# A change to a kernel

A Trainium2 kernel in raw Bass. Each change is traced through the code before it is run; then its result is given, and at the end why.

## The inputs

From the reference program:

~~~python
D_MODEL = 1024
BATCH = 1
SEQ = 512
DEPTH = 1
CHUNK = 64
N_META = 16
Q_BLOCK = 128
HEAD_DIM = 64
N_HEADS_FOX = 8
N_HEADS_SB = 8
WIDTH_FOX = N_HEADS_FOX * HEAD_DIM
WIDTH_SB = N_HEADS_SB * HEAD_DIM
D_FF = 2816
CONV_WIDTH = 3
EPS = 1e-6
SPLIT_SIZES = (WIDTH_FOX, WIDTH_FOX, WIDTH_FOX, N_HEADS_FOX,
               WIDTH_SB, WIDTH_SB, WIDTH_SB, D_MODEL, D_MODEL)
PROJ_WIDTH = sum(SPLIT_SIZES)
SPLIT_POINTS = tuple(sum(SPLIT_SIZES[:i + 1]) for i in range(len(SPLIT_SIZES) - 1))
GRID_W = 64
ATTN_HEADS = 8
ATTN_KV_HEADS = 2
ATTN_HEAD_DIM = 64
ATTN_WIDTH = ATTN_HEADS * ATTN_HEAD_DIM
KV_WIDTH = ATTN_KV_HEADS * ATTN_HEAD_DIM
ROPE_THETA = 10000.0
MLSTM_HEADS = 4
MLSTM_HEAD_DIM = 128
MLSTM_WIDTH = MLSTM_HEADS * MLSTM_HEAD_DIM
MLSTM_CHUNK = 64
CONV_WIDTH_2 = 5
N_GATES = 4 * MLSTM_HEADS
FORGET_BIAS_LO = 3.0
FORGET_BIAS_HI = 6.0
MIX_WIDTH = ATTN_WIDTH + MLSTM_WIDTH
IN_PROJ_WIDTH = ATTN_WIDTH + 2 * KV_WIDTH + 4 * MLSTM_WIDTH + N_GATES
def setup_inputs(seed=0):
    out = dict(first_inputs(seed))
    for name, value in second_inputs(seed + 1).items():
        if name != "x":
            out[name + "_2"] = value
    return out
def setup_inputs(seed=0):
    import zlib
    import numpy as np
    out = dict(_drawn_inputs(seed))
    spreads = {}
    factors = {'conv_b': 3.401,
     'b_ada_2': 2.848,
     'norm_mix_g_2': 8.0,
     'q_norm_g_2': 8.0,
     'k_norm_g_2': 8.0,
     'conv_b_2': 200.0,
     'mlstm_norm_g_2': 32.52,
     'norm_ffn_g_2': 6.052,
     'final_norm_g_2': 22.935}
    for name, (base, spread) in spreads.items():
        noise = np.random.default_rng([zlib.crc32(name.encode()), seed]).standard_normal(out[name].shape)
        drawn = base * np.exp(spread * noise) if base else spread * noise
        out[name] = jnp.asarray(drawn.astype(out[name].dtype))
    for name, factor in factors.items():
        out[name] = (out[name] * factor).astype(out[name].dtype)
    return out
~~~

## The kernel

This version passes the check below. Parts that the changes do not touch are left out, as marked.

~~~python
from contextlib import ExitStack
import numpy as np
import concourse.bass as bass
from concourse import mybir
F = mybir.dt.float32
R = mybir.dt.float32r
ALU = mybir.AluOpType
ACT = mybir.ActivationFunctionType
AX = mybir.AxisListType
P = 128
T1 = 528
Q0 = 12
TQ = T1 - Q0
T2 = 512
# ... lines 15 to 26 left out
CON_PARTS = (("id", 128), ("o1024", 1), ("o128", 1), ("one", 1), ("b_gt", 128), ("b_lt", 128),
             ("b_s", 128), ("b_tos", 128), ("perm", 128), ("b_s32", 32), ("hsel", 2), ("eps", 1),
# ... lines 29 to 34 left out
NCON = _at
# ... lines 36 to 127 left out
NORM_N = (T1, TQ, TQ, T2, T2, T2, T2)
# ... lines 129 to 149 left out
SEMS = (
    "w_hi", "w_lo", "half", "cst", "sq", "sum", "col", "eps", "pow", "spr", "rst", "xs", "xh", "xl",
# ... lines 152 to 162 left out
    "mm_o2", "ev_o2", "o2_s", "mm_w2a", "ev_w2a", "row_t",
# ... lines 164 to 176 left out
def build(nc, W, XT, VECS, CONS, ROPE, OUT):
    with ExitStack() as ctx:
        S = {n: ctx.enter_context(nc.semaphore(n)) for n in SEMS + DMA_SEMS}
# ... lines 180 to 188 left out
        con = sb(ctx, [P, NCON])
# ... lines 190 to 204 left out
        rst = sb(ctx, [P, T1])
# ... lines 206 to 227 left out
        ma = sb(b1, [P, 8, TQ])
        gt = [sb(b1, [P, TQ]) for _ in range(4)]
# ... lines 230 to 234 left out
        acc = [rst[:, 0:512], sq[0][:, 0:512], None, None]
        s_sb.close()
        s_b.close()
        mh = sb(s_m1, [P, 8, TQ], R, side="right")
        ml = sb(s_m1, [P, 8, TQ], R, side="right")
# ... lines 240 to 242 left out
        x2h = sb(s_f, [P, 8, TQ], R)
        x2l = sb(s_f, [P, 8, TQ], R)
        mo = sb(s_f, [P, 8, TQ])
# ... lines 246 to 253 left out
        uc = [sb(s_u, [P, TQ]) for _ in range(2)]
# ... lines 255 to 270 left out
        pm = [sb(b2, [P, T2]) for _ in range(2)] + [rst[:, 0:T2]]
# ... lines 272 to 284 left out
        sig = sb(b2, [P, 4, T2])
# ... lines 286 to 295 left out
        srow = sig[0:2, 0, :]
# ... lines 297 to 301 left out
        cv = [rst[:, 0:T2 + 4], tmp[1][:, 0:T2 + 4]]
        r_sq = [sq[0][:, 0:T2], sq[1][:, 0:T2], sig[:, 1, :]]
# ... lines 304 to 333 left out
        gc = rst[:, 0:T2]
# ... lines 335 to 343 left out
        def bank(b, n, rows=slice(0, P), off=0):
            return psf[rows, 512 * b + off:512 * b + off + n]
# ... lines 346 to 356 left out
        def C(name, rows=P):
            a, b = CON[name]
            return con[0:rows, a:b]
# ... lines 360 to 367 left out
        def norm_acc(i):
            return (tmp[1] if i in (2, 4) else rst)[:, 0:NORM_N[i]]
# ... lines 370 to 377 left out
        def _(sp_):
# ... lines 379 to 404 left out
            sp_.dma_start(con[:, :], CONS).then_inc(S["d_con"], 16)
# ... lines 406 to 431 left out
        def _(po):
            def rstd(i, n):
                po.wait_ge(S["eps"], i + 1)
# ... lines 435 to 454 left out
        def _(pe):
# ... lines 456 to 505 left out
            def norm_sums(i, b, off=0):
                n = NORM_N[i]
                pe.wait_ge(S["sum"], SUM0[i + 1])
                col_stat(norm_acc(i), n, b, True, C("o1024")[:, 0:1], off).then_inc(S["col"], 1)
            def norm_sum_of(i, b, k, off=0):
                n = NORM_N[i]
                pe.wait_ge(S["sq"], 8 * i + k + 1)
                col_stat(sq[k % 2][:, 0:n], n, b, k == 0, C("o1024")[:, 0:1], off).then_inc(S["col"], 1)
            def norm_total(i, b):
                n, ones = NORM_N[i], C("o1024").to_broadcast([P, P])
# ... lines 516 to 524 left out
            def norm_spread(i, b):
                pe.wait_ge(S["pow"], i + 1)
                col_spread(b, NORM_N[i], rcol).then_inc(S["spr"], 2 if i == 4 else 1)
# ... lines 528 to 681 left out
            HQ = (TQ // 2, TQ // 2)
# ... lines 683 to 834 left out
            pe.wait_ge(S["eps"], 2)
# ... lines 836 to 850 left out
            for q in range(2):
# ... lines 852 to 854 left out
                if q == 0:
                    pe.wait_ge(S["pow"], 3)
                    spread_aside(TQ).then_inc(S["spr"], 2)
# ... lines 858 to 917 left out
            pe.wait_ge(S["eps"], 4)
# ... lines 919 to 1012 left out
            def beside_attention(f, part):
                nonlocal w
                if part == 0:
# ... lines 1016 to 1021 left out
                    elif f <= 6:
                        pe.wait_ge(S["ev_o2"], f - 2)
# ... lines 1024 to 1277 left out
                for k in range(4):
                    wh, wl = (x[:, at + 128 * k:at + 128 * k + 128] for x in (wfh, wfl))
                    pe.matmul(out, wh, xh[:, k, :], start=(k == 0 and b in (0, 1)), stop=False, skip_group_check=True)
                    pe.matmul(out, wh, xl[:, k, :], start=False, stop=False, skip_group_check=True)
                    ins = pe.matmul(out, wl, xh[:, k, :], start=False, stop=(k == 3), skip_group_check=True)
                ins.then_inc(S["mm_gu"], 1)
            for f in range(NFAST):
                for b in range(7):
                    fast_product(f, b)
            def free_gu(b):
                if b == 0:
                    pe.wait_ge(S["gu_c"], 2 * NFAST - 2)
                if b == 4:
                    pe.wait_ge(S["gu_c"], 2 * NFAST)
            def turn_out(ks, ts):
                for t in ts:
                    for k in ks:
                        ins = pe.transpose(bank(2 * t + k // 4, 128, off=128 * (k % 4)), xg[:, k, 128 * t:128 * t + 128],
                                           C("id"))
                ins.then_inc(S["spr"], 1)
            def turn_beside(g, c):
                if g == 1 and c == 5:
                    pe.wait_ge(S["xs"], XG0 + 4)
                    turn_out(range(4), (0, 1))
            down(1, "down2", dh2, dl2, free_gu, turn_beside)
            norm_sums(6, 3, 384)
            norm_sum_of(6, 3, 6, 384)
            norm_sum_of(6, 3, 7, 384)
            turn_out(range(4), (2, 3))
            pe.wait_ge(S["xs"], XG0 + 8)
            turn_out(range(4, 8), (0, 2))
            turn_out(range(4, 8), (3,))
# ... lines 1310 to 1316 stand in the diff
                if n >= len(ORDER):
                    return
                width = W_AT[ORDER[n]][1]
                if n >= 2:
                    ac.wait_ge(S[USED[ORDER[n - 2]][0]], USED[ORDER[n - 2]][1])
                ac.wait_ge(S[f"d_w{n % 2}"], 16 * (n // 2 + 1))
                o = W_OFF.get(n, 0)
                ac.activation(whi[:, n % 2, o:o + width], wraw[:, n % 2, 0:width], ACT.Copy).then_inc(S["w_hi"], 1)
            def split_part(n, z):
                if z == 0:
                    ac.wait_ge(S[USED[ORDER[n - 2]][0]], USED[ORDER[n - 2]][1])
                    ac.wait_ge(S[f"d_w{n % 2}"], 16 * (n // 2 + 1))
                ac.activation(part_of(whi, n, z), part_of(wraw, n, z), ACT.Copy).then_inc(S["w_hi"], 1)
            def square(i, k, src, split_src=False):
                n, d = NORM_N[i], DIRECT[i]
                if len(d) == 8:
                    if k >= 2:
                        ac.wait_ge(S["col"], COL0[i] + k - 1)
                elif k == 0:
                    ac.activation(norm_acc(i), src, ACT.Square).then_inc(S["sq"], 1)
                    return
                elif k >= 3 and k - 2 in d:
                    ac.wait_ge(S["col"], COL0[i] + 2 + d.index(k - 2))
                elif k >= 3:
                    ac.wait_ge(S["sum"], SUM0[i] + k - 2)
                out = sq[k % 2][:, 0:n]
                ac.activation(halves(out) if split_src else out, src, ACT.Square).then_inc(S["sq"], 1)
            def eps(i, b, off=0):
                a, z = CON["eps"]
                nc_ = (NORM_N[i] + 127) // 128
                ac.wait_ge(S["col"], COL0[i + 1])
                ac.activation(rcol[:, 0:nc_], bank(b, nc_, off=off), ACT.Identity, bias=con[:, a:z]).then_inc(S["eps"], 1)
# ... lines 1349 to 1355 stand in the diff
            def spread_aside(i):
                n = NORM_N[i]
                ac.wait_ge(S["spr"], i + 1)
                ac.activation(rst[:, 0:512].rearrange("p (b n) -> p b n", b=4), ps[:, 0:4, 264:392], ACT.Copy)
                ac.activation(rst[:, 512:n], bank(3, n - 512, off=392), ACT.Copy).then_inc(S["rst"], 1)
            def apply_norm(a, n, shift, xh, k0=0, k1=8):
                for k in range(k0, k1):
                    ac.wait_ge(S["xs"], XS0[a] + k + 1)
                    if shift is None:
                        ac.activation(xh[:, k, 0:n], tmp[k % 2][:, 0:n], ACT.Copy).then_inc(S["xh"], 1)
                    else:
                        ac.activation(xh[:, k, 0:n], tmp[k % 2][:, 0:n], ACT.Identity, bias=shift(k)).then_inc(S["xh"], 1)
            for k in range(8):
                ac.dma_start(h[:, k, :], XT[k]).then_inc(S[f"d_h{k}"], 16)
            for k in range(8):
                if k % 2 == 0:
                    c = slice(256 * k, 256 * k + 512)
                    ac.wait_ge(S[FIRST_W[k // 2]], 16)
                    ac.activation(whi[:, 0, c], wraw[:, 0, c], ACT.Copy).then_inc(S["w_hi"], 1)
                if k == 0:
                    ac.wait_ge(S["d_vec"], 16)
                ac.wait_ge(S[f"d_h{k}"], 16)
                ac.activation(xuh[:, k, :], h[:, k, :], ACT.Copy, scale=V("g0", k)).then_inc(S["xh"], 1)
            square(0, 0, h[:, 0, :])
            square(0, 1, h[:, 1, :])
            split(1)
            for k in range(2, 8):
                square(0, k, h[:, k, :])
            ac.wait_ge(S["d_con"], 16)
            eps(0, 7, 264)
            spread_aside(0)
            ac.activation(ct[:, :], con[:, 0:T1], ACT.Copy, scale=0.0).then_inc(S["cst"], 1)
# ... lines 1388 to 1401 left out
            def evac_qk(g):
# ... lines 1403 to 1405 left out
                ac.activation(halves(qkb[:, g - 8, :]), pair(2, 264), ACT.Copy, scale=0.125 if g < 12 else 1.0
# ... lines 1407 to 1417 left out
            ac.activation(halves(cf), ps[0:8, 4:6, 0:264], ACT.Identity, bias=V("bf")[0:8, :]).then_inc(S["f_a"], 1)
            ac.preload_act_table_set(EXPLN)
# ... lines 1420 to 1423 left out
            ac.activation(cs, cs, ACT.Exp, scale=-1.0).then_inc(S["f_a"], 1)
            ac.wait_ge(S["f_a"], 3)
            ac.activation(cu, cs, ACT.Ln, bias=1.0).then_inc(S["f_a"], 1)
# ... lines 1427 to 1433 left out
            def fox_exp(n):
# ... lines 1435 to 1438 left out
                if n < 2:
                    ac.activation(b[:, :, :].rearrange("p a n -> p (a n)")[:, 0:T1], bank(4, T1), ACT.Exp,
                                  bias=fxmn[:, n:n + 1], scale=-1.0, accum_out=fxrs[:, n:n + 1]).then_inc(S["fx_ex"], 1)
                else:
                    L = 128 * ((n - 2) % 4) + 128
                    for x in range(2):
                        c = 2 * n + x
                        ac.activation(b[:, x, 0:L], bank(4 + x, L), ACT.Exp, bias=fxmn[:, c:c + 1], scale=-1.0,
# ... lines 1447 to 1453 left out
            def fox_normalise(n):
                L, c = (512, n) if n < 2 else (128 * ((n - 2) % 4) + 128, 2 * n)
                ac.wait_ge(S["fx_ri"], n + 1)
                ac.activation(fxb[n % 2][:, 0, 0:L], fxb[n % 2][:, 0, 0:L], ACT.Copy, scale=fxri[:, c:c + 1]
# ... lines 1458 to 1486 left out
            def sb_sigmoids(n):
# ... lines 1488 to 1497 left out
                ac.activation(dst[1], src, ACT.Sigmoid, scale=-1.0).then_inc(S["k_sg"], 1)
# ... lines 1499 to 1517 left out
            def fill_b(f):
                kind, n = FILL_B[f]
                if kind == "gate":
                    if n >= 4:
                        ac.wait_ge(S["ev_y"] if n < 12 else S["g_sum"], n - 3 if n < 12 else n - 11)
                    ac.wait_ge(S["mm_gate"], n + 1)
                    ac.activation(halves(gt[n % 4][:, :]), pair(0 if f < 20 else (2, 4, 6)[(f - 20) % 3], TQ // 2),
                                  ACT.Sigmoid).then_inc(S["ev_gate"], 1)
                elif n >= 8:
                    ac.wait_ge(S["g_sum"], n - 7)
                    ac.activation(mh[:, n - 8, :], ma[:, n - 8, :], ACT.Copy).then_inc(S["m_hi"], 1)
            for n in range(20):
                if n % 2 == 0:
                    split(AT["ga", 0] + n // 2 + 1)
                if n < 18:
                    sb_sigmoids(n)
                if n < 19:
                    fill_b(n)
                if n >= 2:
                    sb_out(n - 2)
                if 1 <= n <= 18:
                    sb_turned(n - 1)
                if n >= 17:
                    ob_high(n - 17)
            ob_high(3)
            fill_b(19)
            for f in range(20, 32):
                if f % 2 == 0:
                    split(AT["ga", 0] + f // 2 + 1)
                fill_b(f)
            def split_up1():
                n = AT["up", 1]
                ac.wait_ge(S["mm_wout"], 6)
                ac.wait_ge(S[f"d_w{n % 2}"], 16 * (n // 2 + 1))
                ac.activation(u1h, wraw[:, n % 2, 0:CH], ACT.Copy).then_inc(S["w_hi"], 1)
            for c in range(4):
                split(AT["wout", c] + 1)
# ... lines 1555 to 1561 stand in the diff
                    if j % 2:
                        ac.wait_ge(S["mm_wout"], j + 1)
                        ac.activation(halves(mo[:, j, 0:TQ]), pair(2, TQ // 2), ACT.Copy).then_inc(S["ev_wo_a"], 1)
                        ac.wait_ge(S["ev_wo_a"], (j + 1) // 2)
                    else:
                        ac.wait_ge(S["ev_wo_d"], j // 2 + 1)
                    if j < 7:
                        square(1, j, mo[:, j, 0:TQ])
            root(1, 4)
            ac.activation(shr[:, :, 0], modc[:, 0:8], ACT.Copy).then_inc(S["cst"], 1)
            for k in range(8):
                ac.wait_ge(S["rs_b"], k + 1)
                ac.activation(x2h[:, k, :], h[:, k, Q0:T1], ACT.Copy, scale=V("g2", k)).then_inc(S["xh"], 1)
                square(2, k, h[:, k, Q0:T1])
            split(AT["up", 2])
            eps(2, 7, 264)
            spread_aside(2)
            def narrow(d, v, ah, src, made):
                if v >= 4:
                    ac.wait_ge(S["mm_dn"], dn_used(d, v - 4))
                if d == 1 and v < 4:
                    ac.wait_ge(S["mm_gu"], fast_done(NFAST - 1, 2))
                ac.wait_ge(S[made], 22 if v in (2, 3) and d == 0 else v % 22 + 1)
                ac.activation(ah[v % 4][:, :], src[:, v % 22, :], ACT.Copy).then_inc(S["an_hi"], 1)
            for i in range(22):
                if i > 2:
                    split(AT["up", i] + 1)
                if i == 21:
                    narrow(0, 0, dh1, aF, "up_a")
                    narrow(0, 1, dh1, aF, "up_a")
                if i == 1:
                    split(AT["up", 3])
                ac.wait_ge(S["up_u"], 6 * i + 3)
                ac.activation(uu[0][:, :], uu[0][:, :], ACT.Gelu_apprx_tanh).then_inc(S["up_gl"], 1)
            for c in range(22):
                split(AT["down", c] + 1)
                for v in (2 * c + 2, 2 * c + 3):
# ... lines 1599 to 1605 stand in the diff
                            ac.wait_ge(S["mm_dn"], dn_count(0, 0, 10, b))
                            ac.activation(mo[:, b, 0:T2], bank(b, T2), ACT.Copy).then_inc(S["ev_dn_a"], 1)
                            ac.wait_ge(S["ev_dn_a"], (b + 1) // 2)
                        else:
                            ac.wait_ge(S["ev_dn_d"], b // 2 + 1)
                        square(3, b, mo[:, b, 0:T2])
                if c == 21:
                    for b in range(4, 8):
                        ac.wait_ge(S["mm_dn"], dn_count(0, 1, 10, b - 4))
                        square(3, b, bank(b, T2))
                        if b % 2:
                            ac.activation(mo[:, b, 0:T2], bank(b, T2), ACT.Copy).then_inc(S["ev_dn_a"], 1)
            split_part(AT["kq", 0], 0)
            root(3, 0)
            for k in range(8):
                ac.wait_ge(S["rs_b"], 8 + k + 1)
                ac.activation(xmh[:, k, :], X(k), ACT.Copy, scale=gm1[:, k:k + 1]).then_inc(S["xh"], 1)
                square(4, k, X(k))
                if k == 3:
                    split_part(AT["kq", 0], 1)
            eps(4, 7)
            ac.wait_ge(S["mm_q2"], 5)
            ac.activation(srow, bank(5, T2, slice(0, 2)), ACT.Copy).then_inc(S["ev_q2"], 1)
            spread(4, 7)
            ac.wait_ge(S["mm_q2"], 6)
            ac.activation(bcol[:, :], bank(6, 4), ACT.Copy).then_inc(S["ev_q2"], 1)
            def evac_q(n):
                if n == 4:
                    ac.wait_ge(S["mm_q2"], n + 4)
                    ac.activation(qk2[:, QT[n], :], bank(QB[n], T2), ACT.Copy).then_inc(S["ev_q2"], 1)
                    return
                c = (2, 0, 1, 3)[n]
# ... lines 1638 to 1640 left out
                ac.activation(qk2[:, QT[n], :], qk2[:, QT[n], :], ACT.Identity, bias=bcol[:, c:c + 1]).then_inc(S["ev_q2"], 1)
# ... lines 1642 to 1646 left out
            def rope_eps(n):
                a, z = CON["eps"]
                ac.wait_ge(S["r_col"], n + 1)
                ac.activation(rcq[:, 8 * n:8 * n + 8], bank(6, 8, off=8 * n), ACT.Identity, bias=con[:, a:z]
# ... lines 1651 to 1653 left out
                    ac.wait_ge(S["mm_v5"], 5 + t if c == 0 else 10 + 2 * t)
                    ac.activation(v2[:, t, 322 * c:322 * c + 322], bank(t if c == 0 else (13 + t) % 2, 322), ACT.Copy
                                  ).then_inc(S["ev_v5_a"], 1)
            def gqa_exp(u):
                p, t = divmod(u, 4)
                ac.wait_ge(S["gq_mx"], 2 * u + 2)
                for x in range(2):
                    c, r = 2 * u + x, 8 + 8 * p + 2 * t + x
                    if u >= 2:
                        ac.wait_ge(S["gq_tr"], c - 3)
                    ac.activation(gqb[u % 2][:, x, :], bank(score_banks(u) + x, T2), ACT.Exp, bias=gqmn[:, c:c + 1],
                                  scale=rcq[:, r:r + 1], accum_out=gqrs[:, c:c + 1]).then_inc(S["gq_ex"], 1)
            def gqa_turned(u):
                if u >= 2:
                    ac.wait_ge(S["gq_pv"], u - 1)
                ac.wait_ge(S["gq_tr"], 2 * u + 1)
                ac.activation(gqt[u % 2][:, 0, :], bank(6, T2), ACT.Copy).then_inc(S["gq_pa"], 1)
            def gqa_normalise(u):
                ac.wait_ge(S["gq_ri"], u + 1)
                ac.activation(gqb[u % 2][:, 0, :], gqb[u % 2][:, 0, :], ACT.Copy, scale=gqri[:, 2 * u:2 * u + 1]
                              ).then_inc(S["gq_na"], 1)
            def beside_attention(f):
                if f == 0:
                    ac.wait_ge(S["mm_gt"], 1)
                    ac.wait_ge(S["r_col"], 5)
                    ac.wait_ge(S["r_y"], 15)
                    ac.activation(G, bank(0, T2), ACT.Identity, bias=V("gb")).then_inc(S["gt_a"], 1)
                    ac.wait_ge(S["gt_a"], 1)
                    ac.activation(Gt, G, ACT.Abs).then_inc(S["gt_a"], 1)
                    ac.wait_ge(S["gt_a"], 2)
                    ac.activation(Gt, Gt, ACT.Exp, scale=-1.0).then_inc(S["gt_a"], 1)
                    ac.wait_ge(S["gt_a"], 3)
# ... lines 1686 to 1692 stand in the diff
                        ac.wait_ge(S["cv_u"], 5 * j - 5)
                    else:
                        ac.wait_ge(S["cv_z"], 2)
                    ac.wait_ge(S["mm_cv"], j + 1)
                    ac.activation(cv[j % 2][:, 2:2 + T2], bank(f % 2, T2), ACT.Copy).then_inc(S["cv_c"], 1)
                else:
                    evac_v5(1, f - 13)
            def conv_silu(ks):
                for k in ks:
                    ac.wait_ge(S["cv_u"], 5 * k + 5)
                    ac.activation(qkm[:, k, :], qkm[:, k, :], ACT.Silu).then_inc(S["cv_s"], 1)
            def prep(hd, piece):
                if piece < 4:
                    if hd == 1 and piece == 0:
                        ac.wait_ge(S["mm_v5"], 16)
                    if hd >= 2:
                        ac.wait_ge(S["ml_p"], 8 * (hd - 1))
                    ac.wait_ge(S["ml_s"], 4 * hd + piece + 1)
                    ac.activation(S_[hd % 2][:, piece, :], bank(0 if hd else (4, 5, 3, 4)[piece], T2), ACT.Copy,
                                  scale=P ** -0.5).then_inc(S["ev_s"], 1)
                else:
                    e = 2 * hd + piece - 4
                    if e >= 3:
                        ac.wait_ge(S["ml_d"], 4 * e - 8)
                        ac.wait_ge(S["ml_e"], 4 * e - 8)
                    ac.wait_ge(S["ml_b"], e + 1)
                    ac.activation(mb[e % 3][:, :], bank(5 if e == 1 else 2, T2), ACT.Copy, scale=-1.0
                                  ).then_inc(S["ev_b"], 1)
            for n in (0, 1):
                evac_q(n)
                rope_square(n)
            apply_norm(2, T2, lambda k: modc[:, k:k + 1], hnh, 0, 3)
# ... lines 1725 to 1735 left out
            ac.preload_act_table_set(EXPLN)
# ... lines 1737 to 1745 left out
            for u in range(17):
                if u >= 1:
                    beside_attention(u - 1)
                if u == 13:
                    split(gq_split(u))
                if u < 15:
                    gqa_exp(u + 1)
                if gq_split(u) is not None and u != 13:
                    split(gq_split(u))
                if u == 2:
                    for d in range(2):
                        ac.activation(mrow[d][:, :], con[:, 0:T2], ACT.Copy, scale=0.0).then_inc(S["mr_hi"], 1)
                if u == 6:
                    for d in range(2):
                        ac.wait_ge(S["row_t"], 4 * d + 3)
                        ac.wait_ge(S["mr_hi"], 2)
                        ac.activation(mrow[d][0:4, :], rowt[3 * d + 1][:, :], ACT.Copy).then_inc(S["mr_hi"], 1)
                if u < 16:
                    gqa_turned(u)
                if u < 15:
                    gqa_normalise(u + 1)
                if u >= 4 and u % 4 == 0:
                    p = u // 4 - 1
                    ac.wait_ge(S["gq_pv"], 4 * p + 4)
                    ac.activation(yah[:, p, :], bank(7, T2), ACT.Copy).then_inc(S["o_hi"], 1)
                if u == 8:
                    ac.wait_ge(S["gt_d"], 6)
                    ac.wait_ge(S["mr_lo"], 2)
                    ac.activation(ncol[:, :].rearrange("p (d h i) -> p d i h", d=2, h=4),
                                  bank(1, 32, off=32).rearrange("p (d i h) -> p d i h", d=2, h=4), ACT.Exp, scale=-1.0
                                  ).then_inc(S["gt_a"], 5)
                if u == 14:
# ... lines 1778 to 1783 stand in the diff
                    split(AT["wo2a", 0])
                if u == 16:
                    beside_attention(16)
            def weigh(u):
                hd, d, q, i = units[u]
                a0, a1 = span(d, i)
                x, m = pm[u % 3], mb[(2 * hd + d) % 3]
                r0, r1 = (a0 + 128, a1) if d == 0 else (a0, a1 - 128)
                if u >= 3:
                    ac.wait_ge(S["ml_n"], u - 2)
                if u % 4 == 0:
                    ac.wait_ge(S["ev_b"], 2 * hd + d + 1)
                if r0 < r1:
                    c = 16 * d + 4 * i + hd
                    ac.activation(x[:, r0 - a0:r1 - a0], m[:, r0:r1], ACT.Exp, bias=gcol[:, c:c + 1])
                ac.wait_ge(S["ml_d"], u + 1)
                ac.activation(x[:, 128 * i - a0:128 * i - a0 + 128], dg[u % 2][:, :], ACT.Exp).then_inc(S["ml_e"], 1)
            def tail(hd, phase):
                if phase == 0:
                    ac.wait_ge(S["tl_h"], 5 * hd + 3)
                    ac.activation(rb[1][:, :], hm[hd % 2][:, :], ACT.Square).then_inc(S["tl_sq"], 1)
                if phase == 1:
                    a, z = CON["eps"]
                    ac.wait_ge(S["tl_h"], 5 * hd + 4)
                    ac.activation(scol[:, 0:4], scol[:, 0:4], ACT.Identity, bias=con[:, a:z], scale=1 / 128
                                  ).then_inc(S["tl_q"], 1)
                if phase == 6:
                    ac.wait_ge(S["tl_y"], hd + 1)
                    ac.activation(yh[:, hd, :], rb[0][:, :], ACT.Copy).then_inc(S["y_hi"], 1)
            def beside():
                for c in range(4):
                    split(AT["wo2a", c] + 1)
# ... lines 1816 to 1839 left out
            def input_high(j):
# ... lines 1841 to 1845 left out
                ac.activation(xfh[:, j, :], X(j), ACT.Copy, scale=gm2[:, j:j + 1]).then_inc(S["xh"], 1)
# ... lines 1847 to 1858 left out
            eps(5, 7)
# ... lines 1860 to 1863 left out
            for k in range(8):
                s_ = modc[:, 24 + k:25 + k]
                ac.wait_ge(S["xs"], XS0[3] + k + 1)
                if k < 4:
                    ac.activation(b11h[:, k, :], z11[:, k, :], ACT.Identity, bias=s_)
                    ac.activation(b12h[:, k, :], z12[:, k, :], ACT.Identity, bias=s_).then_inc(S["xh"], 1)
                else:
                    ac.activation(b2xh[:, k - 4, :], z_[:, k, :], ACT.Identity, bias=s_).then_inc(S["xh"], 1)
# ... lines 1872 to 1898 left out
            ac.activation(gs[0], gs[0], ACT.Silu, bias=fcol[:, 0:1]).then_inc(S["gu_s"], 1)
# ... lines 1900 to 1938 left out
            for c in range(22):
# ... lines 1940 to 1943 left out
                if c % 11 == 10:
                    for m in range(4):
# ... lines 1946 to 1948 left out
                        ac.activation(xg[:, b, :], X(b), ACT.Copy, scale=V("fg", b)).then_inc(S["xs"], 1)
            eps(6, 3, 384)
            ac.wait_ge(S["an_lo"], 88)
            ac.wait_ge(S["pow"], 7)
            for t in range(4):
                ac.wait_ge(S["spr"], TURNED[2 * t])
                ac.activation(aG[:, 2 * t, :], bank(2 * t, 512), ACT.Copy, scale=rcol[:, t:t + 1]).then_inc(S["ev_dn_a"], 1)
        @block.vector
        def _(dv):
# ... lines 1958 to 1965 left out
            def add(i, k):
                n = NORM_N[i]
# ... lines 1968 to 1975 left out
            def norm_tiles(a, norm, n, src, gain, shift, xh, xl, k0=0, k1=8):
# ... lines 1977 to 1985 left out
                dv.wait_ge(S["rst"], norm + 1)
                for k in range(k0, k1):
                    if k >= 2:
                        dv.wait_ge(S["xl"], XH0[a] + k - 1)
                    dv.scalar_tensor_tensor(out=tmp[k % 2][:, 0:n], in0=src(k), scalar=gain(k), in1=rst[:, 0:n],
# ... lines 1991 to 2009 left out
            def evac_qk(g):
                dv.wait_ge(S["mm_qk"], g + 1)
                if g < 8:
                    dv.scalar_tensor_tensor(out=halves(qka[:, g, :]), in0=pair((2, 0, 4, 6)[g % 4], 264),
                                            scalar=-0.125 if g < 4 else 1.0, in1=halves(rst[:, :]), op0=ALU.mult,
# ... lines 2015 to 2026 left out
            dv.wait_ge(S["rst"], 1)
# ... lines 2028 to 2059 left out
            def fox_normalise(n):
# ... lines 2061 to 2063 left out
                dv.reciprocal(fxri[:, c:c + k], fxrs[:, c:c + k]).then_inc(S["fx_ri"], 1)
# ... lines 2065 to 2153 left out
            def fill_b(f):
                kind, n = FILL_B[f]
                if kind == "y":
                    k, g, src = n % 8, gt[n % 4], pair(0 if f < 20 else (2, 4, 6)[(f - 20) % 3], TQ // 2)
# ... lines 2158 to 2175 left out
                    ada(ada_to(n, 18)[0])
                fill_b(n)
                if n < 18:
                    for a in ada_to(n, 18)[1:]:
                        ada(a)
                if 1 <= n <= 18:
                    sb_turned(n - 1)
                if n >= 17:
                    ob_low(n - 17)
            ob_low(3)
            dv.wait_ge(S["ev_gate"], 12)
            modulation(0, 24, 1, 400, 6)
            dv.wait_ge(S["mod"], 1)
            dv.scalar_tensor_tensor(out=gm1[:, :], in0=modc[:, 8:16], scalar=1.0, in1=V("nm", 0, 8), op0=ALU.add,
                                    op1=ALU.mult).then_inc(S["mod"], 1)
            for f in range(20, 32):
                if f % 2 == 0:
                    split(AT["ga", 0] + f // 2 + 1)
                fill_b(f)
            for c in range(4):
                split(AT["wout", c] + 1)
                for i in range(2):
                    j = 2 * c + i
                    if j % 2 == 0:
                        dv.wait_ge(S["mm_wout"], j + 1)
                        dv.tensor_copy(halves(mo[:, j, 0:TQ]), pair(0, TQ // 2)).then_inc(S["ev_wo_d"], 1)
                    if j >= 2:
                        add(1, j - 1)
            n = AT["up", 1]
            dv.wait_ge(S["w_hi"], split_count(n))
            dv.tensor_tensor(u1l, wraw[:, n % 2, 0:CH], u1h.bitcast(F), ALU.subtract).then_inc(S["w_lo"], 1)
            def x2_low(k):
# ... lines 2208 to 2215 stand in the diff
                                        op0=ALU.mult, op1=ALU.mult).then_inc(S["rs_a"], 1)
                if k == 1:
                    x2_low(0)
                dv.wait_ge(S["rs_a"], k + 1)
                dv.tensor_tensor(h[:, k, Q0:T1], h[:, k, Q0:T1], mo[:, k, :], ALU.add).then_inc(S["rs_b"], 1)
                if k >= 2:
                    x2_low(k - 1)
                if 2 <= k <= 6:
                    add(2, k - 1)
            x2_low(7)
            split(AT["up", 2])
            dv.wait_ge(S["cst"], 10)
            dv.tensor_tensor(shr[:, :, 1], modc[:, 0:8], shr[:, :, 0].bitcast(F), ALU.subtract).then_inc(S["cst"], 1)
            def narrow(d, v, ah, al, src):
                dv.wait_ge(S["an_hi"], 44 * d + v + 1)
                dv.tensor_tensor(al[v % 4][:, :], src[:, v % 22, :], ah[v % 4][:, :].bitcast(F), ALU.subtract
                                 ).then_inc(S["an_lo"], 1)
            dv.wait_ge(S["rst"], 3)
            for j in range(44):
                i, part = j // 2, j % 2
                u, c, col = uu[part], uc[part], i + 22 * part
                if j == 2:
                    split(AT["up", 3])
                if part == 0 and i > 2:
                    split(AT["up", i] + 1)
                if j == 42:
                    narrow(0, 0, dh1, dl1, aF)
                    narrow(0, 1, dh1, dl1, aF)
                if j >= 2:
                    dv.wait_ge(S["up_u"], 3 * j - 3)
                dv.wait_ge(S["mm_up"], j + 1)
                if j == 36:
                    modulation(24, 32, 1, 400, 8)
                dv.tensor_tensor(halves(c[:, :]), pair(2 * (j % 4), TQ // 2), halves(rst[:, 0:TQ]), ALU.mult
# ... lines 2250 to 2253 left out
                dv.tensor_scalar(u[:, :], c[:, 4:TQ], V("cw", 3 * col + 2), V("cb", col), ALU.mult, ALU.add
                                 ).then_inc(S["up_u"], 1)
                dv.wait_ge(S["up_u"], 3 * j + 1)
                dv.scalar_tensor_tensor(out=u[:, :], in0=c[:, 3:TQ - 1], scalar=V("cw", 3 * col + 1), in1=u[:, :],
                                        op0=ALU.mult, op1=ALU.add).then_inc(S["up_u"], 1)
                dv.wait_ge(S["up_u"], 3 * j + 2)
                dv.scalar_tensor_tensor(out=u[:, :], in0=c[:, 2:TQ - 2], scalar=V("cw", 3 * col), in1=u[:, :],
                                        op0=ALU.mult, op1=ALU.add).then_inc(S["up_u"], 1)
                if part == 1:
                    for a in ADA_UP[i]:
                        ada(a)
                    dv.wait_ge(S["up_u"], 3 * j + 3)
                    dv.wait_ge(S["up_gl"], i + 1)
                    dv.tensor_tensor(aF[:, i, :], uu[0][:, :], u[:, :], ALU.mult).then_inc(S["up_a"], 1)
            for c in range(22):
                split(AT["down", c] + 1)
                for v in (2 * c + 2, 2 * c + 3):
                    if v < 44:
                        narrow(0, v, dh1, dl1, aF)
                for a in ADA_DOWN[c]:
                    ada(a)
                if c == 10:
                    modulation(32, 40, 7, 0, 10)
                if c == 21:
                    modulation(40, 48, 0, 0, 12)
                    dv.wait_ge(S["mod"], 5)
                    dv.scalar_tensor_tensor(out=gm2[:, :], in0=modc[:, 32:40], scalar=1.0, in1=V("nf", 0, 8), op0=ALU.add,
                                            op1=ALU.mult).then_inc(S["mod"], 1)
                if c == 10:
                    for b in range(4):
                        if b % 2 == 0:
                            dv.wait_ge(S["mm_dn"], dn_count(0, 0, 10, b))
                            dv.tensor_copy(mo[:, b, 0:T2], bank(b, T2)).then_inc(S["ev_dn_d"], 1)
                        if b >= 2:
                            add(3, b - 1)
            for b in range(3, 7):
                add(3, b)
            for b in (4, 6):
                dv.tensor_copy(mo[:, b, 0:T2], bank(b, T2)).then_inc(S["ev_dn_d"], 1)
            split_part(AT["kq", 0], 0)
            def xm_low(k):
# ... lines 2295 to 2302 stand in the diff
                                        op0=ALU.mult, op1=ALU.mult).then_inc(S["rs_a"], 1)
                if k == 1:
                    xm_low(0)
                dv.wait_ge(S["rs_a"], 9 + k)
                dv.tensor_tensor(X(k), X(k), mo[:, k, 0:T2], ALU.add).then_inc(S["rs_b"], 1)
                if k >= 2:
                    xm_low(k - 1)
                if 2 <= k <= 4:
                    add(4, k - 1)
            xm_low(7)
            split_part(AT["kq", 0], 1)
            def evac_q(n):
                dv.wait_ge(S["mm_q2"], (4, 2, 3, 7)[n])
                dv.tensor_tensor(qk2[:, QT[n], :], bank(QB[n], T2), rst[:, 0:T2], ALU.mult).then_inc(S["r_x"], 1)
            def hn_tiles(k0, k1):
                norm_tiles(2, 4, T2, X, lambda k: gm1[:, k:k + 1], lambda k: modc[:, k:k + 1], hnh, hnl, k0, k1)
            dv.wait_ge(S["rst"], 5)
            evac_q(0)
            evac_q(1)
            hn_tiles(0, 3)
            split(AT["q3", 0])
            hn_tiles(3, 8)
            dv.wait_ge(S["xl"], 40)
            dv.wait_ge(S["d_rope"], 16)
            def rope_tile(n):
                x, at, g = qk2[:, QT[n], :], 0 if n == 0 else 2, "kg" if n == 0 else "qg"
                dv.wait_ge(S["r_pm"], n + 1)
                dv.scalar_tensor_tensor(out=r_rs[n % 2], in0=bank(7, T2), scalar=V(g, 1), in1=rope[:, at + 1, :],
                                        op0=ALU.mult, op1=ALU.mult).then_inc(S["r_y"], 1)
                dv.scalar_tensor_tensor(out=x, in0=x, scalar=V(g), in1=rope[:, at, :], op0=ALU.mult, op1=ALU.mult
                                        ).then_inc(S["r_y"], 1)
                dv.wait_ge(S["r_y"], 3 * n + 2)
# ... lines 2335 to 2391 left out
            def gqa_normalise(u):
                dv.wait_ge(S["gq_ex"], 2 * u + 2)
                dv.reciprocal(gqri[:, 2 * u:2 * u + 2], gqrs[:, 2 * u:2 * u + 2]).then_inc(S["gq_ri"], 1)
# ... lines 2395 to 2402 left out
            dv.wait_ge(S["r_y"], 3)
            dv.tensor_tensor(qk2[:, 4, :], qk2[:, 4, :], bank(4, T2), ALU.mult).then_inc(S["r_x"], 1)
            dv.wait_ge(S["r_x"], 5)
            dv.tensor_copy(qk2[0:64, 5, :], qk2[64:128, 4, :]).then_inc(S["r_dup"], 1)
            dv.tensor_copy(qk2[64:128, 5, :], qk2[0:64, 4, :]).then_inc(S["r_dup"], 1)
            rope_tile(1)
            split(AT["v5", 1])
            rope_tile(2)
            gqa_most(0)
            split(AT["gt2", 0])
            rope_tile(3)
            evac_v5(0, 0)
            rope_tile(4)
            gqa_normalise(0)
            evac_v5(0, 2)
            for u in range(17):
                if u < 15:
                    gqa_most(u + 1)
                if gq_split(u) is not None:
                    split(gq_split(u))
                if 1 <= u <= 5:
                    gate_rows(u - 1)
                if u == 5:
                    dv.wait_ge(S["r_y"], 15)
                    for i in range(2):
                        dv.memset(cv[i], 0.0).then_inc(S["cv_z"], 1)
                if 6 <= u <= 13:
                    evac_conv(u - 6)
                if 14 <= u:
                    evac_v5(1, u - 14)
                if u < 15:
                    gqa_normalise(u + 1)
# ... lines 2435 to 2440 stand in the diff
                    dv.wait_ge(S["o_hi"], 7 + p)
                    dv.tensor_tensor(yal[:, p, :], bank(7, T2), yah[:, p, :].bitcast(F), ALU.subtract
                                     ).then_inc(S["o_lo"], 1)
                if u == 7:
                    for d in range(2):
                        dv.wait_ge(S["mr_hi"], 3 + d)
                        dv.tensor_tensor(mrow[d][32:36, :], rowt[3 * d + 1][:, :], mrow[d][0:4, :].bitcast(F), ALU.subtract
                                         ).then_inc(S["mr_lo"], 1)
# ... lines 2449 to 2460 stand in the diff
            dv.wait_ge(S["ev_v5_d"], 4)
            dv.memset(v2[:, :, 256:644:129], 1.0).then_inc(S["ev_v5_d"], 1)
            def weigh(u):
                hd, d, q, i = units[u]
                if u >= 2:
                    dv.wait_ge(S["ml_e"], u - 1)
                dv.wait_ge(S["ev_b"], 2 * hd + d + 1)
                c = 16 * d + 4 * i + hd
                dv.scalar_tensor_tensor(out=dg[u % 2][:, :], in0=mb[(2 * hd + d) % 3][:, 128 * i:128 * i + 128],
                                        scalar=gcol[:, c:c + 1], in1=C("b_gt") if d == 0 else C("b_lt"), op0=ALU.add,
                                        op1=ALU.add).then_inc(S["ml_d"], 1)
            def weighed(u):
                hd, d, q, i = units[u]
                a0, a1 = span(d, i)
                x = pm[u % 3][:, 0:a1 - a0]
                dv.wait_ge(S["ev_s"], 4 * hd + i + 1)
                dv.wait_ge(S["ml_e"], u + 1)
                dv.tensor_tensor(x, x, S_[hd % 2][:, i, a0:a1], ALU.mult).then_inc(S["ml_p"], 1)
            def divide(g):
                hd, d = divmod(g, 2)
                o, c = heads_of(g), dcol[d][:, 0:4]
                den, n = o[:, :, :, 128:129], four(ncol[:, 16 * d + 4 * hd:16 * d + 4 * hd + 4])
                if g == 0:
                    dv.wait_ge(S["gt_a"], 5)
                dv.wait_ge(S["ml_n"], 4 * g + 4)
                dv.scalar_tensor_tensor(out=four(c), in0=den, scalar=-1.0, in1=n, op0=ALU.mult, op1=ALU.max
                                        ).then_inc(S["tl_d"], 1)
                dv.wait_ge(S["tl_d"], 3 * g + 1)
                dv.tensor_tensor(four(c), four(c), den, ALU.max).then_inc(S["tl_d"], 1)
                dv.wait_ge(S["tl_d"], 3 * g + 2)
                dv.reciprocal(c, c).then_inc(S["tl_d"], 1)
                dv.wait_ge(S["tl_d"], 3 * g + 3)
# ... lines 2493 to 2504 left out
            def tail(hd, phase):
# ... lines 2506 to 2514 left out
                if phase == 5:
                    dv.wait_ge(S["tl_tr"], hd + 1)
                    dv.wait_ge(S["o2_s"], 8)
                    dv.scalar_tensor_tensor(out=rb[0][:, :], in0=bank(7, T2), scalar=V("mg", hd), in1=sig[:, hd, :],
# ... lines 2519 to 2599 left out
            dv.wait_ge(S["rst"], 6)
            for k in range(8):
                dv.scalar_tensor_tensor(out=z_[:, k, :], in0=X(k), scalar=gm2[:, k:k + 1], in1=rst[:, 0:T2], op0=ALU.mult,
# ... lines 2603 to 2663 left out
            for i in range(2):
                dv.tensor_tensor(gs[i], bank(1 + i, T2), rst[:, 0:T2], ALU.mult).then_inc(S["rs_a"], 1)
# ... lines 2666 to 2801 left out
def constants():
# ... lines 2803 to 2824 left out
    put("eps", np.full((128, 1), 1e-6))
# ... lines 2826 to 2855 left out
~~~

## The check

Each version is built for the chip and then run in the instruction-level simulator with its race detector on. The run must end, and the outputs must be finite and agree with the reference within bounds. A version can fail by a data race, a semaphore race, a deadlock, NaN or inf, wrong values, a read of memory that it has not written, or a refusal by the build. The simulator fills memory that was never written with NaN and refuses most reads of bytes that still belong to an earlier tile. The race detector takes semaphore waits and drains, with what follows from them, as order. Queue order serves between TensorE's matmuls and transposes, except in the row-tile case below; on another engine it does not order a compute instruction's write after an earlier compute instruction's read, whatever the distance. It also counts as data races, when nothing orders them, two engines on one PSUM bank and 32-partition quadrant, reads included; two matmuls from different row tiles of one tiling mode into one bank and quadrant; and two Pool instructions in which different Q7 cores both read or both write the same 16 partitions, the cores being counted from each operand's start partition. A wait on an engine's compute instruction covers its earlier compute instructions. Most reads of SBUF or PSUM bytes last written under another tensor's name are refused, padding included.

## Change 1, to the kernel above

~~~diff
--- before.py
+++ after.py
@@ -1310,7 +1310,6 @@
             pe.wait_ge(S["eps"], 7)
             turn_out(range(4, 8), (1,))
         EXPLN = "natural_log_exp_and_others"
-        ROOT = "sqrt_and_others"
         @block.scalar
         def _(ac):
             def split(n):
@@ -1349,7 +1348,9 @@
             def root(i, b):
                 a, z = CON["eps"]
                 ac.wait_ge(S["col"], COL0[i + 1])
-                ac.activation(rst[:, 0:NORM_N[i]], bank(b, NORM_N[i]), ACT.Sqrt, bias=con[:, a:z]).then_inc(S["eps"], 1)
+                ac.activation(rst[:, 0:NORM_N[i]], bank(b, NORM_N[i]), ACT.Ln, bias=con[:, a:z]).then_inc(S["eps"], 1)
+                ac.wait_ge(S["eps"], i + 1)
+                ac.activation(rst[:, 0:NORM_N[i]], rst[:, 0:NORM_N[i]], ACT.Exp, scale=-0.5).then_inc(S["rst"], 1)
             def spread(i, b):
                 ac.wait_ge(S["spr"], i + 1)
                 ac.activation(rst[:, 0:NORM_N[i]], bank(b, NORM_N[i]), ACT.Copy).then_inc(S["rst"], 1)
@@ -1555,7 +1556,7 @@
                 for i in range(2):
                     j = 2 * c + i
                     if j == 7:
-                        ac.preload_act_table_set(ROOT)
+                        ac.preload_act_table_set(EXPLN)
                         split_up1()
                         ac.wait_ge(S["mm_wout"], j + 1)
                         square(1, j, pair(2, TQ // 2), True)
@@ -1599,7 +1600,7 @@
                     if v < 44:
                         narrow(0, v, dh1, aF, "up_a")
                 if c == 20:
-                    ac.preload_act_table_set(ROOT)
+                    ac.preload_act_table_set(EXPLN)
                 if c == 10:
                     for b in range(4):
                         if b % 2:
@@ -1686,7 +1687,7 @@
                     ac.activation(Gu, Gt, ACT.Ln, bias=1.0).then_inc(S["gt_a"], 1)
                 elif f <= 4:
                     ac.wait_ge(S["mm_o2"], f)
-                    ac.activation(sig[:, f - 1, :], bank(f % 2, T2), ACT.Exp, scale=-1.0).then_inc(S["ev_o2"], 1)
+                    ac.activation(sig[:, f - 1, :], bank(f % 2, T2), ACT.Copy).then_inc(S["ev_o2"], 1)
                 elif f <= 12:
                     j = f - 5
                     if j >= 2:
@@ -1778,6 +1779,9 @@
                     conv_silu((0, 4, 1, 5))
                 if u == 15:
                     conv_silu((2, 6, 3, 7))
+                    for k in range(4):
+                        ac.wait_ge(S["ev_o2"], k + 1)
+                        ac.activation(sig[:, k, :], sig[:, k, :], ACT.Tanh, scale=0.5).then_inc(S["o2_s"], 1)
                     ac.preload_act_table_set(EXPLN)
                     prep(0, 0)
                     prep(0, 1)
@@ -2208,8 +2212,6 @@
                 dv.wait_ge(S["xh"], 17 + k)
                 dv.scalar_tensor_tensor(out=x2l[:, k, :], in0=h[:, k, Q0:T1], scalar=V("g2", k),
                                         in1=x2h[:, k, :].bitcast(F), op0=ALU.mult, op1=ALU.subtract).then_inc(S["xl"], 1)
-            dv.wait_ge(S["eps"], 2)
-            dv.reciprocal(rst[:, 0:TQ], rst[:, 0:TQ]).then_inc(S["rst"], 1)
             dv.wait_ge(S["rst"], 2)
             for k in range(8):
                 dv.scalar_tensor_tensor(out=mo[:, k, :], in0=mo[:, k, :], scalar=V("g1", k), in1=rst[:, 0:TQ],
@@ -2295,8 +2297,6 @@
                 dv.wait_ge(S["xh"], 25 + k)
                 dv.scalar_tensor_tensor(out=xml[:, k, :], in0=X(k), scalar=gm1[:, k:k + 1], in1=xmh[:, k, :].bitcast(F),
                                         op0=ALU.mult, op1=ALU.subtract).then_inc(S["xl"], 1)
-            dv.wait_ge(S["eps"], 4)
-            dv.reciprocal(rst[:, 0:T2], rst[:, 0:T2]).then_inc(S["rst"], 1)
             dv.wait_ge(S["rst"], 4)
             for k in range(8):
                 dv.scalar_tensor_tensor(out=mo[:, k, 0:T2], in0=mo[:, k, 0:T2], scalar=V("g3", k), in1=rst[:, 0:T2],
@@ -2435,6 +2435,9 @@
                 if u < 16:
                     gqa_turned(u)
                 if u == 16:
+                    for k in range(4):
+                        dv.wait_ge(S["o2_s"], k + 1)
+                        dv.tensor_scalar(sig[:, k, :], sig[:, k, :], 0.5, 0.5, ALU.mult, ALU.add).then_inc(S["o2_s"], 1)
                     split(AT["wo2a", 0])
                 if u >= 4 and u % 4 == 0:
                     p = u // 4 - 1
@@ -2449,12 +2452,6 @@
                 if u == 8:
                     dv.wait_ge(S["mm_gt"], 2)
                     dv.tensor_copy(gcol[:, :], bank(1, 32)).then_inc(S["gt_d"], 6)
-                if 3 <= u <= 6:
-                    e = sig[:, u - 3, :]
-                    dv.wait_ge(S["ev_o2"], u - 2)
-                    dv.tensor_scalar(e, e, 1.0, None, ALU.add).then_inc(S["o2_s"], 1)
-                    dv.wait_ge(S["o2_s"], 2 * u - 5)
-                    dv.reciprocal(e, e).then_inc(S["o2_s"], 1)
             dv.wait_ge(S["gt_d"], 6)
             dv.wait_ge(S["mm_v5"], 16)
             dv.wait_ge(S["ev_v5_a"], 4)
~~~

### Trace

1. The hunks in order.
 - The name `ROOT` goes.
 - `root(i, b)`: ACT.Sqrt becomes ACT.Ln into `rst` (inc `eps`), a wait on `eps`, and ACT.Exp in place with scale -0.5 (inc `rst`).
 - Two preloads (at `j == 7` and at `c == 20`) take EXPLN.
 - `beside_attention` for f = 1..4: Exp with scale -1 into `sig[:, f-1, :]` becomes Copy; `ev_o2` unchanged.
 - Scalar, `u == 15`: four Tanh in place on `sig[:, k, :]`, each incrementing `o2_s`.
 - Vector: the reciprocals after `eps` 2 and `eps` 4 go, with their waits and `rst` increments.
 - Vector, `u == 16`: four `tensor_scalar` on `sig[:, k, :]`, each waiting `o2_s` k+1 and incrementing `o2_s`.
 - Vector, `3 <= u <= 6`: the add/reciprocal pairs, with their `ev_o2` waits and eight `o2_s` increments, go.

2. `ROOT`: both printed users are replaced, and EXPLN is defined one line above. Uses in left-out lines cannot be seen. The verdict does not rest on them.

3. `root(1, 4)`. `ac.wait_ge(S["col"], COL0[2])` precedes Ln, as it preceded Sqrt, so PE has finished reading `norm_acc(1)`, which is `rst[:, 0:516]`, before Ln overwrites it. Ln takes bank 4 at fp32 with a per-partition bias, legal for ScalarE. Then `ac.wait_ge(S["eps"], 2)`: `eps(0, 7, 264)` brings `eps` to 1 and Ln to 2, so the in-place Exp is ordered after Ln. exp(-0.5 ln v) equals 1/sqrt(v), and v is a mean square plus 1e-6, so the logarithm's argument is positive.

4. Does the count on `rst` still agree? `spread_aside(0)` gives 1, root(1) Exp gives 2, `spread_aside(2)` gives 3, root(3) Exp gives 4, `spread(4, 7)` gives 5. Vector waits for 2, 4 and 5 as before. The even values used to come from Vector's reciprocal and now come from Scalar. Scalar cannot reach `spread_aside(2)` until `rs_b` reaches 8, which Vector increments only after `rst` 2. Each value has one source.

5. The removed waits on `eps` 2 and 4: do they order anything else on Vector? The wait on `rst` 2 names an ACT compute instruction issued after Ln and after `ac.activation(halves(mo[:, 7...` for j = 7, and a wait on a compute instruction covers its engine's earlier compute instructions. So Vector's reads of `mo` remain ordered. The WAR on `rst` before the next writer closes through `rs_a` and `rs_b`: `add` into `h` waits `rs_a` k+1, and ACT waits `rs_b` k+1 for all eight k. The same shape holds at root(3, 0) with `rs_b` 16. PE's own `eps` 2 and `eps` 4 waits free the PSUM bank, and Ln, the last reader of that bank, still increments `eps`.

6. Copy into `sig`. f = 1..4 runs at u = 2..5, writing rows 0..3 from banks 1, 0, 1, 0 after `mm_o2` f. The write has the same time and place as the old Exp, and PE's `ev_o2` f-2 wait sees unchanged counts. The earlier uses of `sig` as `srow` and `r_sq` meet the same write as before. Closed.

7. Tanh at Scalar's u = 15: `ac.wait_ge(S["ev_o2"], k + 1)` waits for absolute values. `ev_o2` counts only the four copies among printed lines, the k-th copy giving k+1, so Tanh k follows its own copy. 0.5·tanh(x/2)+0.5 is the sigmoid, so the value is right if Vector reads the finished Tanh.

8. The total on `o2_s`: four from Scalar and four from Vector make 8, and `dv.wait_ge(S["o2_s"], 8)` in `tail` phase 5 is met. No deadlock.

9. But do Vector's intermediate waits name the right event? By hand, on the schedule in which Scalar has completed only Tanh 0:
 - k = 0: `dv.wait_ge(S["o2_s"], 1)`; o2_s = 1, passes. `tensor_scalar` on row 0 completes and increments `o2_s` to 2.
 - k = 1: `dv.wait_ge(S["o2_s"], 2)`; o2_s = 2 by Vector's own increment, passes. Row 1 may still hold the raw copy, or be under Tanh 1's write.
 - k = 2: after row 1 completes, o2_s = 3 meets wait 3. k = 3: 4 meets wait 4.
 So one Tanh can satisfy all four waits. The other extreme, all four Tanh done first, also meets them. The value 2 can therefore come from Tanh 1 or from Vector's first `tensor_scalar`.

10. Does an earlier Vector wait already cover Tanh 1..3? Before the block at u = 16 Vector has run `evac_v5(1, 2)`, `gqa_turned(15)` and `gqa_normalise(15)`. The last waits `gq_ex` 32, which Scalar gives in `gqa_exp(15)` at its u = 14, before Tanh. `evac_v5(1, 2)` is the counterpart of Scalar's f = 15, at Scalar's u = 16; its matmul reuses bank 1, last emptied for f = 13 by Vector itself at its u = 14. The bodies of Vector's `gqa_turned` and `evac_v5` are left out. The wait on `o_hi` 7+p stands after the new block. No printed line orders Vector's increments after Tanh 3.

11. Could queue order rescue it? Vector's FIFO says nothing of Scalar's progress: the Trainium skill's page on the architecture describes engines as independent processors ordered only by semaphores. The old pair used `o2_s` from Vector alone, with `ev_o2` naming Scalar's event, so each value had one source. The new code mixes two unordered sources in one counter.

12. Consequence: on a schedule with Scalar far ahead the numbers come out right, but the detector looks at ordering. The ambiguous wait, `o2_s` 2 at k = 1, comes ahead of the access it guards, `sig[:, 1, :]`, which would itself be an unordered read and write against Tanh 1.

13. Weighing: the norm rewrite, the table sets and the sigmoid identity hold on the printed lines. The `o2_s` waits at 2, 3 and 4 can be met by Tanh or by Vector's own increments, with nothing visible ordering the two. The ambiguity is met before the data race on `sig` that follows from it, so a semaphore race is forecast, with the data race as the alternative report.

Verdict before the run: it fails with a semaphore race (chance of passing: 6 in 100).

### Result

The version failed with a semaphore race.

~~~text
SemaphoreRace: DVE (I-16515) waits for semaphore $206 o2_s >= 2, which can be met by Activation (I-13327) (incremented it to 2) and also by DVE (I-16513) (incremented it to 5): on hardware the wait may pass after either.
~~~

## Trying a fix

Step 9 found it: DVE's wait for `o2_s` >= 2 accepts Tanh 1 (I-13327) or DVE's own I-16513. The repair lets the Tanh raise `ev_o2` to 5..8, makes Vector wait there, and keeps the `o2_s` total at 8 by steps of two.

~~~diff
--- before.py
+++ after.py
@@ -1782,5 +1782,5 @@
                     for k in range(4):
                         ac.wait_ge(S["ev_o2"], k + 1)
-                        ac.activation(sig[:, k, :], sig[:, k, :], ACT.Tanh, scale=0.5).then_inc(S["o2_s"], 1)
+                        ac.activation(sig[:, k, :], sig[:, k, :], ACT.Tanh, scale=0.5).then_inc(S["ev_o2"], 1)
                     ac.preload_act_table_set(EXPLN)
                     prep(0, 0)
@@ -2437,6 +2437,6 @@
                 if u == 16:
                     for k in range(4):
-                        dv.wait_ge(S["o2_s"], k + 1)
-                        dv.tensor_scalar(sig[:, k, :], sig[:, k, :], 0.5, 0.5, ALU.mult, ALU.add).then_inc(S["o2_s"], 1)
+                        dv.wait_ge(S["ev_o2"], k + 5)
+                        dv.tensor_scalar(sig[:, k, :], sig[:, k, :], 0.5, 0.5, ALU.mult, ALU.add).then_inc(S["o2_s"], 2)
                     split(AT["wo2a", 0])
                 if u >= 4 and u % 4 == 0:
~~~

Among printed lines `ev_o2` now rises only on Scalar, by four copies and then four Tanh, so 5..8 each name one Tanh; earlier waits for 1..4 keep their copies. `o2_s` rises only on Vector and reaches 8 for `tail`. Scalar's u = 15 needs nothing from Vector's u = 16 block, so no cycle is seen. What remains is a left-out use of either counter, or an order that the removed Vector waits at u = 3..6 supplied. Chance of passing: 85 in 100.

The patched version passed the check.

The run confirms that the check finds no counted wait open to increments that nothing orders, and that no left-out line upset either counter; the patched version was not run on a chip. The patch cures the fault: row k still needs only Tanh k, so the overlap of later Tanh with earlier rows stays, and nothing of the change is given up. The steps of two keep `dv.wait_ge(S["o2_s"], 8)` as printed. No other printed place needs mending.

## Why change 1 failed

The rule comes from the check's message: a counted wait must not be open to either of two increments that nothing orders. Before the change `o2_s` rose on Vector alone, while `ev_o2` named Scalar's event, so each value had one source.

A chip could be harmed. The Trainium skill's page on the architecture has the engines run independently and synchronise only through semaphores. If Scalar lags, Vector may rescale a row before its Tanh is done and leave a wrong sigmoid. Not run.

The trace in hindsight. The forecast was right. Step 9 decided it, and its "The other extreme, all four Tanh done first" is the order in the message.

One detail of step 10 is not shown: that bank 1 was last emptied by Vector for f = 13. The copy in Scalar's `evac_v5` is nested under a left-out line, and the waits for 4 on both `ev_v5_a` and `ev_v5_d` suggest that the two engines share these tiles. The counts hold on recount: `rst` 1 to 5, `o2_s` 4 + 4 = 8, `gq_ex` 32 from `gqa_exp(15)`.

Step 10 rested partly on the left-out bodies of `gqa_turned` and `evac_v5`; the result settles that nothing in them orders the second Tanh against Vector's first increment. The pass of the patched version bears out, for the simulator, what steps 2 to 7 hold of the norm rewrite, the table sets, the copies and the sigmoid identity.

To carry over. When a change makes two engines increment one semaphore, check for each wait on it whether the value could be reached without the event that the wait is meant to name, by increments of any engine, the waiting one included. An increment that the wait does not count is safe if it is ordered after the wait, or after the increments that the wait counts.
